# A change to a kernel

A Trainium2 kernel in Tile. Each change is traced through the code before it is run; then its result is given, and at the end why.

## The inputs

From the reference program:

~~~python
D_MODEL = 1024
BATCH = 1
SEQ = 512
DEPTH = 2
N_A_LAYERS = max(1, DEPTH // 2)
N_B_LAYERS = DEPTH - N_A_LAYERS
SSM_GROUP = 16
SSM_GROUPS = D_MODEL // SSM_GROUP
SSM_STATE = 64
STEP_MIN = 1e-3
STEP_MAX = 1e-1
N_HEADS = 16
QK_NOPE_DIM = 64
QK_ROPE_DIM = 32
QK_DIM = QK_NOPE_DIM + QK_ROPE_DIM
V_DIM = 64
Q_LORA_RANK = 384
KV_LORA_RANK = 256
ROPE_THETA = 10000.0
Q_BLOCK = 128
D_FF = -(-8 * D_MODEL // (3 * 256)) * 256
EPS = 1e-6
NEG_INF = -1e30
kernel_name = 'yoco_s5_mla_hybrid'
~~~

The reference program's inputs, by name, type and shape:

~~~text
x: float32 [1, 512, 1024]
positions: int32 [1, 512]
mix_norm: float32 [2, 1024]
ffn_norm: float32 [2, 1024]
ffn_w_gate_up: float32 [2, 1024, 5632]
ffn_w_down: float32 [2, 2816, 1024]
ssm_w_in: float32 [1, 1024, 1024]
ssm_lambda_re: float32 [1, 64, 64]
ssm_lambda_im: float32 [1, 64, 64]
ssm_log_step: float32 [1, 64]
ssm_b_re: float32 [1, 64, 64, 16]
ssm_b_im: float32 [1, 64, 64, 16]
ssm_c_re: float32 [1, 64, 16, 64]
ssm_c_im: float32 [1, 64, 16, 64]
ssm_d: float32 [1, 1024]
ssm_w_glu: float32 [1, 1024, 2048]
kv_in_norm: float32 [1024]
mla_w_kv_a: float32 [1024, 288]
mla_kv_a_norm: float32 [256]
mla_w_kv_b: float32 [256, 2048]
mla_k_nope_norm: float32 [64]
mla_k_rope_norm: float32 [32]
mla_w_q_a: float32 [1, 1024, 384]
mla_q_a_norm: float32 [1, 384]
mla_w_q_b: float32 [1, 384, 1536]
mla_q_nope_norm: float32 [1, 64]
mla_q_rope_norm: float32 [1, 32]
mla_w_o: float32 [1, 1024, 1024]
~~~

## The kernel

This version passes the check below. Parts that the changes do not touch are left out, as marked.

~~~python
from contextlib import ExitStack
import numpy as np
import concourse.bass as bass
from concourse import mybir
F32 = mybir.dt.float32
F32R = mybir.dt.float32r
BF16 = mybir.dt.bfloat16
I32 = mybir.dt.int32
AF = mybir.ActivationFunctionType
ALU = mybir.AluOpType
AX = mybir.AxisListType
PSUM = bass.MemoryType.PSUM
P = 128
D = 1024
S = 512
KD = D // P
DFF = 2816
KF = DFF // P
T = 4
C = S // T
NPAIR = 32
NCT = 8
PPC = NPAIR // NCT
H = 16
RQ = 384
RKV = 256
EPS = 1e-6
MAGIC = 12582912.0
LOG2E = 1.4426950408889634
PI = float(np.float32(np.pi))
def _round12(v):
    m, e = np.frexp(np.float64(v))
    return float(np.ldexp(np.round(m * 4096.0) / 4096.0, e))
INV1 = _round12(1.0 / (2.0 * np.pi))
INV2 = _round12(1.0 / (2.0 * np.pi) - INV1)
INV3 = float(np.float32(1.0 / (2.0 * np.pi) - INV1 - INV2))
LN2H = _round12(np.log(2.0))
LN2L = float(np.float32(np.log(2.0) - LN2H))
TWO_PI_DOWN = float(np.nextafter(np.float32(2.0 * np.pi), np.float32(0.0)))
TWO_PI_SAFE = TWO_PI_DOWN * (1.0 - 2.0 ** -22)
def const_table():
    p = np.arange(P)
    cols = {}
    cols["ident"] = np.eye(P)
    cols["kvec"] = np.broadcast_to(np.concatenate([np.arange(16), 16 * np.arange(8)]), (P, 24))
    cols["rep"] = np.zeros((P, T, P))
    for i in range(T):
        for r in range(32):
            cols["rep"][r, i, i * 32 + r] = 1.0
    cols["rep"] = cols["rep"].reshape(P, T * P)
    cols["g2mask"] = np.stack([((p // 16) % 2) == g2 for g2 in range(2)], axis=1)
    cols["kdelta"] = (p[:, None] % 16) == np.arange(16)[None, :]
    cols["causal"] = np.where(np.arange(P)[None, :] <= p[:, None], 0.0, -1e30)
    inv = np.float32(10000.0) ** (-np.arange(0, 32, 2, dtype=np.float32) / np.float32(32))
    cols["invfreq"] = np.broadcast_to(inv, (P, 16))
    cols["ones"] = np.ones((P, P))
    off, at, parts = {}, 0, []
    for n, a in cols.items():
        off[n] = (at, at + a.shape[1])
        at += a.shape[1]
        parts.append(np.asarray(a, np.float32))
    return np.concatenate(parts, axis=1), off
_CONST, _COFF = const_table()
TCARGS = {"schedule_with_timeline_sim": True}
class Trunk:
    def __init__(self, ctx, tc, a):
        self.ctx, self.tc, self.nc, self.a = ctx, tc, tc.nc, a
        nc = self.nc
        self.const = ctx.enter_context(tc.tile_pool(name="const", bufs=1))
        self.wp = ctx.enter_context(tc.tile_pool(name="wp", bufs=1))
        self.ct = self.const.tile([P, _CONST.shape[1]], F32, name="ctab")
        self.sm = self.const.tile([P, a["smalls"].shape[1]], F32, name="smalls")
        self.x = self.const.tile([P, KD, S], F32, name="x")
        self.hp = ctx.enter_context(tc.tile_pool(name="hp", bufs=1))
        self.eps = self.const.tile([P, 1], F32, name="eps")
        nc.vector.memset(self.eps, EPS)
        self.halfpi = self.const.tile([P, 1], F32, name="halfpi")
        nc.vector.memset(self.halfpi, float(np.pi / 2))
    def c(self, n):
        lo, hi = _COFF[n]
        return self.ct[:, lo:hi]
    def s(self, n):
        lo, hi = self.soff[n]
        return self.sm[:, lo:hi]
    def banks(self, st, **tags):
        self.psp = st.enter_context(self.tc.tile_pool(name="psp", bufs=1, space=PSUM))
        self.nb = tags
    def ps(self, tag="ps"):
        return self.psp.tile([P, 512], F32, name="ps_" + tag, tag=tag, bufs=self.nb[tag])
    def weights(self, src, shape, gain=None):
        nc = self.nc
        cols = int(np.prod(shape))
        w = self.wp.tile([P, 1024], F32, name="w", bufs=2)[:, :cols]
        wh = self.wp.tile([P, 1024], F32R, name="wh", bufs=3)[:, :cols]
        wl = self.wp.tile([P, 1024], F32R, name="wl", bufs=3)[:, :cols]
        nc.sync.dma_start(out=w, in_=src)
        if gain is not None:
            m = cols // gain.shape[1]
            wv = w.rearrange("p (k m) -> p k m", m=m)
            nc.gpsimd.tensor_tensor(out=wv, in0=wv, in1=gain.unsqueeze(2).broadcast_to([P, gain.shape[1], m]), op=ALU.mult)
        nc.scalar.activation(out=wh, in_=w, func=AF.Copy)
        nc.vector.tensor_tensor(out=wl, in0=w, in1=wh.bitcast(F32), op=ALU.subtract)
        if len(shape) > 1:
            names = "abcd"[:len(shape)]
            pat = f"p ({' '.join(names)}) -> p {' '.join(names)}"
            kw = {n: d for n, d in zip(names, shape)}
            wh, wl = wh.rearrange(pat, **kw), wl.rearrange(pat, **kw)
        return wh, wl
    def mm3(self, out, lhs, rhs, start, stop):
        nc = self.nc
        (lh, ll), (rh, rl) = lhs, rhs
        nc.tensor.matmul(out=out, lhsT=lh, rhs=rh, start=start, stop=False)
        nc.tensor.matmul(out=out, lhsT=lh, rhs=rl, start=False, stop=False)
        nc.tensor.matmul(out=out, lhsT=ll, rhs=rh, start=False, stop=stop)
    def products(self, outs, ws, hs, split=False):
        n = len(hs)
        for ks in ((range(n - 1), range(n - 1, n)) if split else (range(n),)):
            for out, w in zip(outs, ws):
                for k in ks:
                    self.mm3(out, (w[0][:, k], w[1][:, k]), hs[k], k == 0, k == n - 1)
    def split(self, hi, lo, src, gain=None):
        nc = self.nc
        if gain is None:
            nc.scalar.activation(out=hi, in_=src, func=AF.Copy)
            nc.vector.tensor_tensor(out=lo, in0=src, in1=hi.bitcast(F32), op=ALU.subtract)
        else:
            nc.scalar.activation(out=hi, in_=src, func=AF.Copy, scale=gain)
            nc.vector.scalar_tensor_tensor(out=lo, in0=src, scalar=gain, in1=hi.bitcast(F32), op0=ALU.mult, op1=ALU.subtract)
    def rsqrt(self, pool, out, src, scale, tag):
        v = self.nc.vector
        shp = list(out.shape)
        x = pool.tile(shp, F32, name=tag + "x")
        t = pool.tile(shp, F32, name=tag + "t")
        y = pool.tile(shp, I32, name=tag + "y")
        v.tensor_scalar(out=x, in0=src, scalar1=scale, scalar2=EPS, op0=ALU.mult, op1=ALU.add)
        v.tensor_scalar(out=y, in0=x.bitcast(I32), scalar1=-0.5, scalar2=1597463007.0, op0=ALU.mult, op1=ALU.add)
        y = y.bitcast(F32)
        for k in range(3):
            v.tensor_tensor(out=t, in0=y, in1=x, op=ALU.mult)
            v.scalar_tensor_tensor(out=t, in0=t, scalar=-0.5, in1=y, op0=ALU.mult, op1=ALU.mult)
            v.scalar_tensor_tensor(out=out if k == 2 else y, in0=t, scalar=1.5, in1=y, op0=ALU.add, op1=ALU.mult)
    def round_off(self, out, src, scale=1.0):
        v = self.nc.vector
        v.tensor_scalar(out=out, in0=src, scalar1=scale, scalar2=MAGIC, op0=ALU.mult, op1=ALU.add)
        v.tensor_scalar(out=out, in0=out, scalar1=-MAGIC, scalar2=None, op0=ALU.add)
    def exp_exact(self, pool, out, src, tag):
        v = self.nc.vector
        shp = list(out.shape)
        x = pool.tile(shp, F32, name=tag + "x")
        n = pool.tile(shp, F32, name=tag + "n")
        r = pool.tile(shp, F32, name=tag + "r")
        q = pool.tile(shp, F32, name=tag + "q")
        e = pool.tile(shp, I32, name=tag + "e")
        v.tensor_scalar(out=x, in0=src, scalar1=-87.0, scalar2=88.0, op0=ALU.max, op1=ALU.min)
        self.round_off(n, x, LOG2E)
        v.scalar_tensor_tensor(out=r, in0=n, scalar=-LN2H, in1=x, op0=ALU.mult, op1=ALU.add)
        v.scalar_tensor_tensor(out=r, in0=n, scalar=-LN2L, in1=r, op0=ALU.mult, op1=ALU.add)
        cs = [1.0 / 5040, 1.0 / 720, 1.0 / 120, 1.0 / 24, 1.0 / 6, 0.5, 1.0]
        v.tensor_scalar(out=q, in0=r, scalar1=cs[0], scalar2=None, op0=ALU.mult)
        for cc in cs[1:]:
            v.scalar_tensor_tensor(out=q, in0=q, scalar=cc, in1=r, op0=ALU.add, op1=ALU.mult)
        v.tensor_scalar(out=e, in0=n, scalar1=127.0, scalar2=8388608.0, op0=ALU.add, op1=ALU.mult)
        v.scalar_tensor_tensor(out=out, in0=q, scalar=1.0, in1=e.bitcast(F32), op0=ALU.add, op1=ALU.mult)
    def turns(self, pool, x, tag):
        v = self.nc.vector
        shp = list(x.shape)
        xh = pool.tile(shp, F32R, name=tag + "xh")
        xl = pool.tile(shp, F32, name=tag + "xl")
        f = pool.tile(shp, F32, name=tag + "f")
        n = pool.tile(shp, F32, name=tag + "n")
        s = pool.tile(shp, F32, name=tag + "s")
        v.tensor_copy(out=xh, in_=x)
        xf = xh.bitcast(F32)
        v.tensor_tensor(out=xl, in0=x, in1=xf, op=ALU.subtract)
        v.tensor_scalar(out=f, in0=xf, scalar1=INV1, scalar2=None, op0=ALU.mult)
        self.round_off(n, f)
        v.tensor_tensor(out=f, in0=f, in1=n, op=ALU.subtract)
        v.tensor_scalar(out=s, in0=xl, scalar1=INV2, scalar2=None, op0=ALU.mult)
        for y, k in ((xf, INV3), (xl, INV1), (xf, INV2)):
            v.scalar_tensor_tensor(out=s, in0=y, scalar=k, in1=s, op0=ALU.mult, op1=ALU.add)
        p = pool.tile(shp, F32, name=tag + "p")
        v.tensor_tensor(out=p, in0=f, in1=s, op=ALU.add)
        self.round_off(n, p)
        v.tensor_tensor(out=p, in0=f, in1=n, op=ALU.subtract)
        v.tensor_tensor(out=p, in0=p, in1=s, op=ALU.add)
        return f, s, p
    def sincos(self, sin, cos, turns):
        nc = self.nc
        nc.scalar.activation(out=sin, in_=turns, func=AF.Sin, scale=TWO_PI_SAFE)
        nc.scalar.activation(out=turns, in_=turns, func=AF.Abs)
        nc.scalar.activation(out=cos, in_=turns, func=AF.Sin, scale=-TWO_PI_SAFE, bias=self.halfpi)
    def load(self):
        nc, a = self.nc, self.a
        nc.sync.dma_start(out=self.sm, in_=a["smalls"])
    def pair(self, k, name):
        return [self.hp.tile([P, S], F32R, name=f"{name}{x}{k}", tag=f"h{x}{k}") for x in "hl"]
    def sumsq(self, k, src=None, acc=None, n="acc"):
        nc = self.nc
        if k == 0:
            acc = self.hp.tile([P, S], F32, name=n)
            nc.scalar.activation(out=acc, in_=self.x[:, k, :] if src is None else src, func=AF.Square)
            return acc
        sq = self.hp.tile([P, S], F32, name="sq", bufs=2)
        nc.scalar.activation(out=sq, in_=self.x[:, k, :] if src is None else src, func=AF.Square)
        nc.gpsimd.tensor_tensor(out=acc, in0=acc, in1=sq, op=ALU.add)
        return acc
    def normed(self, gain, name):
        hs, acc = [], None
        for k in range(KD):
            h = self.pair(k, name)
            self.split(h[0], h[1], self.x[:, k], None if gain is None else self.s(gain)[:, k:k + 1])
            acc = self.sumsq(k, acc=acc)
            hs.append(h)
        return hs, acc
    def s5(self):
        tc, nc, a = self.tc, self.nc, self.a
        with ExitStack() as st:
            self.banks(st, x=4, g=4)
            zp = st.enter_context(tc.tile_pool(name="s5z", bufs=1))
            with ExitStack() as inner:
                zs, gps = self.s5_core(inner, zp)
            for m in range(KD):
                if m >= 2:
                    gps = []
                    for gsel in range(2):
                        w = self.weights(a["w_glu"][2 * m + gsel], (KD, P))
                        ps = self.ps("x")
                        for k in range(KD):
                            self.mm3(ps, (w[0][:, k], w[1][:, k]), zs[k], k == 0, k == KD - 1)
                        gps.append(ps)
                val, gate = gps[2 * m:2 * m + 2] if m < 2 else gps
                sg = self.hp.tile([P, S], F32, name="sg", tag="sq", bufs=2)
                nc.scalar.activation(out=sg, in_=gate, func=AF.Sigmoid)
                nc.vector.tensor_tensor(out=sg, in0=val, in1=sg, op=ALU.mult)
                nc.vector.tensor_tensor(out=self.x[:, m], in0=self.x[:, m], in1=sg, op=ALU.add)
    def s5_core(self, st, zp):
        tc, nc, a = self.tc, self.nc, self.a
        v, g = nc.vector, nc.gpsimd
        sp = st.enter_context(tc.tile_pool(name="s5s", bufs=1))
        hs = []
        w_in = {0: [self.weights(a["w_in"][0], (4, 256))]}
        for k in range(KD):
            nc.sync.dma_start(out=self.x[:, k, :], in_=a["xT"][:, k, :])
            if k == 3:
                w_in[0].append(self.weights(a["w_in"][1], (4, 256)))
        w_in[1] = [self.weights(a["w_in"][2 + hf], (4, 256)) for hf in range(2)]
        nc.scalar.dma_start(out=self.ct, in_=a["consts"])
        bcs_ = {}
        def load_bc(t):
            bcs_[t] = sp.tile([P, PPC, 4, 16], F32, name="bc", bufs=3)
            nc.sync.dma_start(out=bcs_[t], in_=a["ssm_bc"][t])
        for t in range(3):
            load_bc(t)
        for k in range(KD):
            h = [z.rearrange("p (i c) -> p i c", i=T) for z in self.pair(k, "s")]
            self.split(h[0], h[1], self.x[:, k].rearrange("p (c i) -> p i c", i=T), self.s("mix0")[:, k:k + 1])
            hs.append(h)
        cp = st.enter_context(tc.tile_pool(name="s5c", bufs=2))
        sqs = []
        for k in range(KD):
            sqs.append(cp.tile([P, S], F32, name="xsq", tag=("ra", "rb", "rc", "rd")[k % 4]))
            nc.scalar.activation(out=sqs[k], in_=self.x[:, k], func=AF.Square)
        def t32(n, *more):
            return sp.tile([P, NPAIR, *more], F32, name=n)
        def tt(out, x, y, op, eng=v):
            eng.tensor_tensor(out=out, in0=x, in1=y, op=op)
        M_, A_, S_ = ALU.mult, ALU.add, ALU.subtract
        lr, li = self.s("lam_re"), self.s("lam_im")
        step = t32("step")
        self.exp_exact(sp, step, self.s("log_step"), "e")
        th, ls, dr = t32("th"), sp.tile([P, 2, NPAIR], F32, name="ls"), sp.tile([P, 2, NPAIR], F32, name="dr")
        tt(th, li, step, M_)
        tt(ls[:, 0], lr, step, M_)
        v.tensor_scalar(out=ls[:, 1], in0=ls[:, 0], scalar1=float(T), scalar2=None, op0=M_)
        self.exp_exact(sp, dr.rearrange("p a b -> p (a b)"), ls.rearrange("p a b -> p (a b)"), "d")
        decay, rho = dr[:, 0], dr[:, 1]
        f1, s1, ph = self.turns(sp, th, "t")
        F4, n1 = t32("F4"), t32("n1")
        v.tensor_scalar(out=F4, in0=f1, scalar1=float(T), scalar2=None, op0=M_)
        self.round_off(n1, F4)
        tt(F4, F4, n1, S_)
        v.tensor_scalar(out=s1, in0=s1, scalar1=float(T), scalar2=None, op0=M_)
        phi = t32("phi")
        tt(phi, F4, s1, A_)
        phh = sp.tile([P, NPAIR], F32R, name="phh")
        phl = t32("phl")
        v.tensor_copy(out=phh, in_=phi)
        phf = phh.bitcast(F32)
        tt(phl, F4, phf, S_)
        tt(phl, phl, s1, A_)
        sn, cs = t32("sn"), t32("cs")
        bsn, bcs = t32("bsn", 24), t32("bcs", 24)
        self.sincos(sn, cs, ph)
        Ar, Ai, Gr, Gi = t32("Ar", T + 1), t32("Ai", T + 1), t32("Gr", T), t32("Gi", T)
        g.memset(Ar[:, :, 0:1], 1.0)
        g.memset(Ai[:, :, 0:1], 0.0)
        tt(Ar[:, :, 1], decay, cs, M_)
        tt(Ai[:, :, 1], decay, sn, M_)
        mm = cp.tile([P, 4, NPAIR, T], F32, name="mm", tag="W", bufs=1)
        mm = [mm[:, j] for j in range(4)]
        def cmul(orr, oi, ar, ai, br, bi):
            n = orr.shape[2]
            q = [m[:, :, 0:n] for m in mm]
            tt(q[0], ar, br, M_)
            tt(q[1], ai, bi, M_)
            tt(q[2], ar, bi, M_, g)
            tt(q[3], ai, br, M_, g)
            tt(orr, q[0], q[1], S_)
            tt(oi, q[2], q[3], A_, g)
        def bT(x, n):
            return x.broadcast_to([P, NPAIR, n])
        cmul(Ar[:, :, 2:3], Ai[:, :, 2:3], Ar[:, :, 1:2], Ai[:, :, 1:2], Ar[:, :, 1:2], Ai[:, :, 1:2])
        cmul(Ar[:, :, 3:5], Ai[:, :, 3:5], bT(Ar[:, :, 2:3], 2), bT(Ai[:, :, 2:3], 2), Ar[:, :, 1:3], Ai[:, :, 1:3])
# ... lines 314 to 326 left out
        DI = sp.tile([P, NPAIR, 16], F32, name="DI")
        tt(DI[0:32], self.s("dskip")[0:32].unsqueeze(2).broadcast_to([32, NPAIR, 16]),
           self.c("kdelta")[0:32].unsqueeze(1).broadcast_to([32, NPAIR, 16]), M_, g)
        NB = 2
        Wbd = [sp.tile([P, PPC, 2, T, 2, 16], F32, name=f"Wbd{i}") for i in range(NB)]
        Obd = [sp.tile([P, PPC, 2, T, 2, 16], F32, name=f"Obd{i}") for i in range(NB)]
        Kp = [sp.tile([P, PPC, 2 * T - 1, 16], F32, name=f"Kp{i}") for i in range(NB)]
        Xr = [sp.tile([P, PPC, C], F32, name=f"Xr{i}") for i in range(NB)]
        Xi = [sp.tile([P, PPC, C], F32, name=f"Xi{i}") for i in range(NB)]
# ... lines 336 to 343 left out
        def project(half, tag="x"):
            q, i2 = divmod(half, 2)
            if q not in w_in:
                w_in[q] = [self.weights(a["w_in"][2 * q + hf], (4, 256)) for hf in range(2)]
            if i2 == 0:
                Us[q] = cp.tile([P, 2 * PPC, T, 2, 16], F32, name="U")
            ups = self.ps(tag)
            for j in range(2):
                for k in range(KD):
                    w = w_in[q][k // 4]
                    i = 2 * i2 + j
                    self.mm3(ups[:, j * 256:(j + 1) * 256], (hs[k][0][:, i, :], hs[k][1][:, i, :]),
                             (w[0][:, k % 4, :], w[1][:, k % 4, :]), k == 0, k == KD - 1)
            halves[half] = ups
        def evacuate(half):
            q, i2 = divmod(half, 2)
            ups = halves.pop(half)
            for j in range(2):
                i = 2 * i2 + j
                nc.scalar.activation(out=Us[q][:, :, T - 1 - i, :, :], in_=ups[:, j * 256:(j + 1) * 256].rearrange("p (a b k) -> p a b k", a=8, b=2),
                                     func=AF.Copy, scale=rs[:, i:i + 1])
        def coefs(t):
            pr = slice(t * PPC, (t + 1) * PPC)
            b = t % NB
            bc = bcs_.pop(t)
            if t + 3 < NCT:
                load_bc(t + 3)
            B0, B1, C0, C1 = (bc[:, :, j, :] for j in range(4))
            def bb(x, n):
                return x.unsqueeze(2).broadcast_to([P, PPC, n, 16])
            def gg(x, n):
                return x[:, pr, :].unsqueeze(3).broadcast_to([P, PPC, n, 16])
            W = cp.tile([P, PPC, 2, T, 16], F32, name="W", bufs=1)
            for c, (x, y, op) in enumerate(((B0, B1, S_), (B1, B0, A_))):
                ma = cp.tile([P, PPC, T, 16], F32, name="wa", tag="ea")
                mb = cp.tile([P, PPC, T, 16], F32, name="wb", tag="eb")
# ... lines 380 to 382 left out
            E = cp.tile([P, PPC, 2, T + 1, 16], F32, name="E")
            ea = cp.tile([P, PPC, T + 1, 16], F32, name="ea")
            eb = cp.tile([P, PPC, T + 1, 16], F32, name="eb")
# ... lines 386 to 388 left out
            ea2 = cp.tile([P, PPC, T + 1, 16], F32, name="ea")
            eb2 = cp.tile([P, PPC, T + 1, 16], F32, name="eb")
# ... lines 391 to 399 left out
        def base():
            for hf in range(2):
                hs16 = slice(16 * hf, 16 * hf + 16)
                rt, ru, rv, rw = (cp.tile([P, 16, 24], F32, name="tab" + n, tag=n) for n in ("ra", "rb", "rc", "rd"))
                kb = self.c("kvec").unsqueeze(1).broadcast_to([P, 16, 24])
                def b24(x):
                    return x[:, hs16].unsqueeze(2).broadcast_to([P, 16, 24])
                tt(ru, kb, b24(phi), M_)
                tt(rv, kb, b24(phl), M_, g)
# ... lines 409 to 413 left out
        def rotor(t):
            pr = slice(t * PPC, (t + 1) * PPC)
            Sn = cp.tile([P, PPC, C], F32, name="Sn")
            Cs = cp.tile([P, PPC, C], F32, name="Cs")
            t1 = cp.tile([P, PPC, C], F32, name="t1", tag="ra")
            t2 = cp.tile([P, PPC, C], F32, name="t2", tag="rc")
            def lo16(x):
                return x[:, pr, 0:16].unsqueeze(2).broadcast_to([P, PPC, 8, 16])
            def hi16(x):
                return x[:, pr, 16:24].unsqueeze(3).broadcast_to([P, PPC, 8, 16])
            for o, x, y in ((Cs, bcs, bcs), (t1, bsn, bsn), (Sn, bsn, bcs), (t2, bcs, bsn)):
                tt(o.rearrange("p a (b c) -> p a b c", b=8), lo16(x), hi16(y), M_)
# ... lines 426 to 428 left out
        def spread(t):
            for g2 in range(2):
                h = slice(64 * g2, 64 * g2 + 64)
                for c in range(2):
                    nc.scalar.activation(out=Obd[t % NB][h, :, c, :, g2, :], in_=coef[t]["E"][h, :, c, 1:, :], func=AF.Copy)
        def taps(t):
            pr = slice(t * PPC, (t + 1) * PPC)
            b = t % NB
            E = coef[t]["E"]
# ... lines 438 to 446 left out
        def turn_w(t):
            WT = []
            for c in range(2):
                ps_w = self.ps("x")
                for pp in range(PPC):
                    nc.tensor.transpose(out=ps_w[:, pp * P:(pp + 1) * P], in_=Wbd[t % NB][:, pp, c].rearrange("p a b c -> p (a b c)"), identity=ident)
                w = cp.tile([P, PPC, P], F32, name=f"WT{c}", bufs=1)
                nc.scalar.activation(out=w.rearrange("p a b -> p (a b)"), in_=ps_w, func=AF.Copy)
                WT.append(w)
            coef[t]["WT"] = WT
        def toeplitz(t):
            tps = self.ps("x")
            for j in range(T):
                nc.tensor.matmul(out=tps[:, 0:256], lhsT=self.c("rep")[0:32, j * P:(j + 1) * P],
                                 rhs=Kp[t % NB][0:32, :, j:j + T, :].rearrange("p a b c -> p a (b c)"),
                                 start=j == 0, stop=j == T - 1)
            Tb = cp.tile([P, PPC, T, 2, 16], F32, name="Tb")
            for g2 in range(2):
                for hf in range(2):
                    nc.scalar.activation(out=Tb[:, :, 2 * hf:2 * hf + 2, g2, :],
                                         in_=tps[:, 0:256].rearrange("p (a b c) -> p a b c", a=PPC, b=T)[:, :, 2 * hf:2 * hf + 2, :],
                                         func=AF.Copy, scale=self.c("g2mask")[:, g2:g2 + 1])
            coef[t]["Tb"] = Tb
        def turn_u(t):
            uT = cp.tile([P, PPC, C], F32, name="uT")
            ps_u = self.ps("x")
            for pp in range(PPC):
                nc.tensor.transpose(out=ps_u[:, pp * C:(pp + 1) * C],
                                    in_=Us[t // 2][:, (t % 2) * PPC + pp].rearrange("p a b c -> p (a b c)"), identity=ident)
            nc.scalar.activation(out=uT.rearrange("p a b -> p (a b)"), in_=ps_u, func=AF.Copy)
            states[t] = uT
        def scan(t):
            b = t % NB
            Sn, Cs, WT, uT = coef[t]["Sn"], coef[t]["Cs"], coef[t]["WT"], states[t]
            V = []
            for c in range(2):
                ps_v = self.ps("x")
                for pp in range(PPC):
                    nc.tensor.matmul(out=ps_v[:, pp * C:(pp + 1) * C], lhsT=WT[c][:, pp], rhs=uT[:, pp], start=True, stop=True)
                V.append(ps_v.rearrange("p (a b) -> p a b", a=PPC))
            ra, rb, rc, rd = (cp.tile([P, PPC, C], F32, name=n) for n in ("ra", "rb", "rc", "rd"))
            tt(ra, V[0], Cs, M_)
# ... lines 489 to 501 left out
            tt(rb[:, :, :n], rc[:, :, :n], Sn[:, :, :n], M_)
            tt(rd[:, :, :n], rc[:, :, :n], Cs[:, :, :n], M_)
            tt(xr, xr, rb[:, :, :n], S_, g)
            tt(xi, xi, rd[:, :, :n], A_, g)
        def outputs(t):
            b = t % NB
            Tb, uT = coef[t]["Tb"], states[t]
            ps_y = self.ps("x")
            for pp in range(PPC):
                o = ps_y[:, pp * P:(pp + 1) * P]
                nc.tensor.matmul(out=o, lhsT=uT[:, pp], rhs=Tb[:, pp].rearrange("p a b c -> p (a b c)"), start=True, stop=False)
                nc.tensor.matmul(out=o, lhsT=Xr[b][:, pp], rhs=Obd[b][:, pp, 0].rearrange("p a b c -> p (a b c)"), start=False, stop=False)
                nc.tensor.matmul(out=o, lhsT=Xi[b][:, pp], rhs=Obd[b][:, pp, 1].rearrange("p a b c -> p (a b c)"), start=False, stop=True)
            Y = cp.tile([P, T, PPC, 32], F32, name="Y", bufs=1)
            nc.scalar.activation(out=Y.rearrange("p j a k -> p a j k"), in_=ps_y.rearrange("p (a j k) -> p a j k", a=PPC, j=T),
                                 func=AF.Gelu_apprx_tanh)
            states[t] = Y
        def turn_y(t):
            Y = states[t]
            ps_z = self.ps("x")
            for j in range(T):
                nc.tensor.transpose(out=ps_z[:, j * C:(j + 1) * C], in_=Y[:, j].rearrange("p a k -> p (a k)"), identity=ident)
            z = [zp.tile([P, S], F32R, name=f"z{x}{t}") for x in "hl"] if t < 2 else self.pair(t - 2, "z")
            self.split(*[y.rearrange("p (c j) -> p c j", j=T) for y in z], ps_z.rearrange("p (j c) -> p c j", j=T))
            zs.append(z)
        def partial(k):
            if k == 0:
                gps.extend(self.ps("g") for _ in range(4))
            w = self.weights(a["w_glu4"][k], (4, P))
            for m in range(4):
                self.mm3(gps[m], (w[0][:, m], w[1][:, m]), zs[k], k == 0, k == KD - 1)
        project(0)
        project(1)
        for k in range(1, 5):
            tt(sqs[0], sqs[0], sqs[k], A_, g)
        for k in range(6, 8):
            tt(sqs[5], sqs[5], sqs[k], A_)
        rps = self.ps("g")
        for i in range(T):
            for k in (0, 5):
                nc.tensor.matmul(out=rps[:, i:i + 1], lhsT=sqs[k].rearrange("p (c i) -> p i c", i=T)[:, i], rhs=self.c("ones")[:, 0:1],
                                 start=k == 0, stop=k == 5)
        rs = sp.tile([P, T], F32, name="rs")
        self.rsqrt(sp, rs, rps[:, 0:T], 1.0 / D, "n")
        evacuate(0)
        evacuate(1)
        for half in (2, 3):
            project(half)
            evacuate(half)
        coefs(0)
        spread(0)
        turn_u(0)
        taps(0)
        turn_w(0)
        base()
        rotor(0)
        scan(0)
        coefs(1)
        spread(1)
        taps(1)
        turn_w(1)
        toeplitz(0)
        project(4, "g")
        toeplitz(1)
        project(5, "g")
        coefs(2)
        for t in range(NCT):
            if t + 1 < NCT:
                turn_u(t + 1)
            if t < 2:
                evacuate(2 * t + 4)
                evacuate(2 * t + 5)
            if t + 2 < NCT:
                taps(t + 2)
            if t + 1 < NCT:
                rotor(t + 1)
                scan(t + 1)
            if t + 2 < NCT:
                turn_w(t + 2)
            if t == 0:
                project(6)
            outputs(t)
            if t + 2 < NCT:
                toeplitz(t + 2)
            if t == 0:
                project(7)
            if t > 0:
                partial(t - 1)
            turn_y(t)
            if t + 2 < NCT:
                spread(t + 2)
            if t + 3 < NCT:
                coefs(t + 3)
        partial(NCT - 1)
        return zs, gps
    def ffn(self, l, out=None):
        tc, nc, a = self.tc, self.nc, self.a
        v = nc.vector
        wgu, wd = a[f"w_gu{l}"], a[f"w_down{l}"]
        with ExitStack() as st:
            self.banks(st, ps=8)
            fp = st.enter_context(tc.tile_pool(name=f"ffn{l}", bufs=1))
            ah = [fp.tile([P, S], F32R, name=f"ah{k}") for k in range(KF)]
            al = [fp.tile([P, S], F32R, name=f"al{k}") for k in range(KF)]
            hs, acc = self.normed(f"ffn{l}", "f")
            rstd = fp.tile([P, S], F32, name="rstd")
            for j in range(KF):
                ws = [self.weights(wgu[2 * j + half], (KD, P)) for half in range(2)]
                pss = [self.ps() for half in range(2)]
                self.products(pss, ws, hs, split=j == 0)
                if j == 0:
                    sp = self.ps()
                    nc.tensor.matmul(out=sp, lhsT=self.c("ones"), rhs=acc, start=True, stop=True)
                    with tc.tile_pool(name=f"fr{l}", bufs=1) as rp:
                        self.rsqrt(rp, rstd, sp, 1.0 / D, "fr")
                    tp = st.enter_context(tc.tile_pool(name=f"ft{l}", bufs=2))
                gt = tp.tile([P, S], F32, name="gt")
                sg = tp.tile([P, S], F32, name="sg")
                v.tensor_tensor(out=gt, in0=pss[0], in1=rstd, op=ALU.mult)
                nc.scalar.activation(out=sg, in_=gt, func=AF.Silu)
                ut = tp.tile([P, S], F32, name="ut")
                v.tensor_tensor(out=ut, in0=pss[1], in1=rstd, op=ALU.mult)
                v.tensor_tensor(out=ut, in0=ut, in1=sg, op=ALU.mult)
                self.split(ah[j], al[j], ut)
            for m in range(KD):
                ps = self.ps()
                for part, (k0, k1) in enumerate(((0, 8), (8, 16), (16, KF))):
                    w = self.weights(wd[m, :, k0 * P:k1 * P], (k1 - k0, P))
                    for k in range(k0, k1):
                        self.mm3(ps, (w[0][:, k - k0], w[1][:, k - k0]), (ah[k], al[k]), k == 0, k == KF - 1)
                for c in (slice(0, S),) if out is None or m < KD - 1 else (slice(0, S // 2), slice(S // 2, S)):
                    v.tensor_tensor(out=self.x[:, m, c], in0=self.x[:, m, c], in1=ps[:, c], op=ALU.add)
                    if out is not None:
                        nc.sync.dma_start(out=out[:, m, c], in_=self.x[:, m, c])
    def mla(self):
        tc, nc, a = self.tc, self.nc, self.a
        v, g = nc.vector, nc.gpsimd
        M_, A_, S_ = ALU.mult, ALU.add, ALU.subtract
        ident = self.c("ident")
        def tt(out, x, y, op, eng=v):
            eng.tensor_tensor(out=out, in0=x, in1=y, op=op)
        with ExitStack() as st:
            self.banks(st, s=3, pt=2, po=1, a=2)
            hs, acc = self.normed(None, "m")
            lp = st.enter_context(tc.tile_pool(name="mlal", bufs=1))
            self.qp = st.enter_context(tc.tile_pool(name="mlaq", bufs=2))
            ip = st.enter_context(tc.tile_pool(name="mlai", bufs=1))
            pos = ip.tile([P, 4], I32, name="pos")
            nc.scalar.dma_start(out=pos, in_=a["positions"])
            posf = ip.tile([P, 4], F32, name="posf")
            v.tensor_copy(out=posf, in_=pos)
            ang = ip.tile([P, 4, 16], F32, name="ang")
            tt(ang, posf.unsqueeze(2).broadcast_to([P, 4, 16]), self.c("invfreq").unsqueeze(1).broadcast_to([P, 4, 16]), M_)
            _, _, ph = self.turns(ip, ang, "a")
            sn = ip.tile([P, 4, 16], F32, name="sn")
            cs = ip.tile([P, 4, 16], F32, name="cs")
            self.sincos(sn, cs, ph)
            tabs = {}
            for w in ("q", "k"):
                gn = self.s(w + "rope")
                for n, tab, half in (("c1", cs, 0), ("s2", sn, 1), ("s1", sn, 0), ("c2", cs, 1)):
                    z = lp.tile([P, 4, 16], F32, name=f"rt{w}{n}")
                    tt(z, tab, gn[:, 16 * half:16 * half + 16].unsqueeze(1).broadcast_to([P, 4, 16]), M_)
                    tabs[w, n] = z
            maskb = lp.tile([P, P], BF16, name="maskb")
            identb = lp.tile([P, P], BF16, name="identb")
            g.tensor_copy(out=maskb, in_=self.c("causal"))
            g.tensor_copy(out=identb, in_=ident)
            low = {}
            sacc = {}
            kr_raw = ip.tile([32, S], F32, name="krraw")
            specs = [(n, m) for n, nt in (("kr", 1), ("kv", 2), ("q", 3)) for m in range(nt)]
            for group in (specs[:2], *([z] for z in specs[2:])):
                ws = [self.weights(a["w_" + n + "_a"][m], (KD, 32 if n == "kr" else P), self.s("mix1" if n == "q" else "kvin")) for n, m in group]
                pss = [self.ps("a") for _ in group]
                self.products([ps[0:32] if n == "kr" else ps for ps, (n, m) in zip(pss, group)], ws, hs, len(group) > 1)
                for ps, (n, m) in zip(pss, group):
                    if n == "kr":
                        nc.scalar.activation(out=kr_raw, in_=ps[0:32], func=AF.Copy)
                        continue
                    ch = lp.tile([P, S], F32R, name=f"{n}h{m}")
                    cl = lp.tile([P, S], F32R, name=f"{n}l{m}")
                    self.split(ch, cl, ps, self.s(n + "a")[:, m:m + 1])
                    low.setdefault(n, []).append((ch, cl))
                    sacc[n] = self.sumsq(m, ps, sacc.get(n), n + "acc")
            def columns(z):
                cps = self.ps("s")
                for b in range(4):
                    nc.tensor.matmul(out=cps[:, b:b + 1], lhsT=z[:, b * P:(b + 1) * P], rhs=self.c("ones")[:, 0:1], start=True, stop=True)
                return cps[:, 0:4]
            rs = lp.tile([P, 4], F32, name="rs")
            self.rsqrt(ip, rs, columns(acc), 1.0 / D, "r1")
            rs2 = ip.tile([P, 4], F32, name="rs2")
            tt(rs2, rs, rs, M_)
            tf = lp.tile([P, 3, 4], F32, name="tf")
            tfs = lp.tile([P, 3, 4], F32, name="tfs")
            for j, (n, dim) in enumerate((("kv", RKV), ("q", RQ))):
                tr = ip.tile([P, 4], F32, name="tr" + n)
                v.scalar_tensor_tensor(out=tr, in0=columns(sacc[n]), scalar=1.0 / dim, in1=rs2, op0=M_, op1=M_)
                self.rsqrt(ip, tr, tr, 1.0, "r" + n)
                tt(tf[:, j], tr, rs, M_)
                if j == 1:
                    v.tensor_copy(out=tf[:, 2], in_=tf[:, 1])
                for i, hd in ((0, 64),) if j == 0 else ((1, 64), (2, 32)):
                    v.scalar_tensor_tensor(out=tfs[:, i], in0=tf[:, j], scalar=1.0 / hd, in1=tf[:, j], op0=M_, op1=M_)
            v.tensor_scalar(out=tf[:, 1:3], in0=tf[:, 1:3], scalar1=96.0 ** -0.5, scalar2=None, op0=M_)
            kps = self.ps("s")
            for b in range(4):
                nc.tensor.transpose(out=kps[:, 32 * b:32 * b + 32], in_=kr_raw[:, b * P:(b + 1) * P], identity=ident[0:32, 0:32])
            kr = ip.tile([P, 4, 32], F32, name="kr")
            v.tensor_copy(out=kr.rearrange("p a b -> p (a b)"), in_=kps[:, 0:128])
            krs = ip.tile([P, 4, 32], F32, name="krs")
            tt(krs, kr, kr, M_)
            kss = ip.tile([P, 4], F32, name="kss")
            v.reduce_sum(out=kss, in_=krs, axis=AX.X)
            v.scalar_tensor_tensor(out=kss, in0=kss, scalar=1.0 / 32, in1=rs2, op0=M_, op1=M_)
            ksr = ip.tile([P, 4], F32, name="ksr")
            self.rsqrt(ip, ksr, kss, 1.0, "r3")
            tt(ksr, ksr, rs, M_)
            tt(kr, kr, ksr.unsqueeze(2).broadcast_to([P, 4, 32]), M_)
            krot = lp.tile([P, 4, 32], F32, name="krot")
            t1 = ip.tile([P, 4, 16], F32, name="t1")
            t2 = ip.tile([P, 4, 16], F32, name="t2")
# ... lines 725 to 731 left out
    def attention(self, low, krot, tabs, tf, tfs, maskb, identb):
        tc, nc, a = self.tc, self.nc, self.a
        v, g = nc.vector, nc.gpsimd
        M_, A_, S_ = ALU.mult, ALU.add, ALU.subtract
        ident = self.c("ident")
        def tt(out, x, y, op, eng=v):
            eng.tensor_tensor(out=out, in0=x, in1=y, op=op)
# ... lines 739 to 741 left out
        def open_quarter(qt):
            wkv = self.weights(a["w_kv_b"][qt], (2, 512))
            wq = [self.weights(a["w_q_b"][qt, :, 384 * k:384 * (k + n)], (n, 384)) for k, n in ((0, 2), (2, 1))]
            Kt = qp.tile([P, 4, 4, 96], F32, name="Kt")
            Qt = qp.tile([P, 4, 4, 96], F32, name="Qt")
            Vt = qp.tile([P, 4, 2, 192], F32, name="Vt", bufs=3)
            ss = qp.tile([P, 3, 4, 4], F32, name="ss")
            g.memset(Vt[:, :, :, 64:128], 0.0)
            g.tensor_copy(out=Kt[:, :, :, 64:96], in_=krot.unsqueeze(2).broadcast_to([P, 4, 4, 32]))
            quarters[qt] = (wkv, wq, Kt, Qt, Vt, ss)
        def proj_kv(qt, b):
# ... lines 753 to 761 left out
            sq = qp.tile([P, 4, 64], F32, name="sqk")
            tt(sq, Kt[:, b, :, 0:64], Kt[:, b, :, 0:64], M_, g)
            v.reduce_sum(out=ss[:, 0, b], in_=sq, axis=AX.X)
        def proj_q(qt, b):
            wkv, wq, Kt, Qt, Vt, ss = quarters[qt]
            tk = slice(b * P, (b + 1) * P)
            pq = self.ps("a")[:, 0:384]
            for k, (ch, cl) in enumerate(low["q"]):
                self.mm3(pq, (ch[:, tk], cl[:, tk]), tuple(z[:, k % 2] for z in wq[k // 2]), k == 0, k == 2)
            pq3 = pq.rearrange("p (h d) -> p h d", h=4)
            nc.scalar.activation(out=Qt[:, b], in_=pq3, func=AF.Copy)
            sq2 = qp.tile([P, 4, 96], F32, name="sqq")
            nc.scalar.activation(out=sq2, in_=Qt[:, b], func=AF.Square)
            v.reduce_sum(out=ss[:, 1, b], in_=sq2[:, :, 0:64], axis=AX.X)
            v.reduce_sum(out=ss[:, 2, b], in_=sq2[:, :, 64:96], axis=AX.X)
        def close_quarter(qt):
            wkv, wq, Kt, Qt, Vt, ss = quarters[qt]
            sc = qp.tile([P, 3, 4, 4], F32, name="sc")
# ... lines 780 to 782 left out
            def bc(j, n):
                return sc[:, j].unsqueeze(3).broadcast_to([P, 4, 4, n])
            tt(Kt[:, :, :, 0:64], Kt[:, :, :, 0:64], bc(0, 64), M_, g)
            tt(Qt[:, :, :, 64:96], Qt[:, :, :, 64:96], bc(2, 32), M_)
            q1, q2 = Qt[:, :, :, 64:80], Qt[:, :, :, 80:96]
            r1, r2, r3, r4 = (qp.tile([P, 4, 4, 16], F32, name=f"rq{j}", bufs=1) for j in range(4))
# ... lines 789 to 793 left out
        def turn(h, w):
            z = quarters[h // 4][3 if w == "q" else 2]
            ps = self.ps("a")
            for b in range(4):
                nc.tensor.transpose(out=ps[0:96, b * P:(b + 1) * P], in_=z[:, b, h % 4, :], identity=ident)
            o = qp.tile([96, S], F32, name=w + "T")
            nc.scalar.activation(out=o, in_=ps[0:96], func=AF.Copy, scale=self.s(w + "nope")[0:96, 0:1])
            heads[h, w] = o
        def scores(h):
            qT, kT = heads[h, "q"], heads[h, "k"]
            mx = qp.tile([P, 4], F32, name="mx")
            sm = qp.tile([P, 4], F32, name="sm")
            pbs = [None] * 4
            b2 = self.ps("s")
            for i in (0, 2, 1, 3):
                n = (i + 1) * P
                bank = b2 if i in (0, 2) else self.ps("s")
                ps = bank[:, 384:512] if i == 0 else bank[:, 0:n]
                nc.tensor.matmul(out=ps, lhsT=qT[:, i * P:n], rhs=kT[:, 0:n], start=True, stop=False)
                nc.tensor.matmul(out=ps[:, i * P:n], lhsT=identb, rhs=maskb, start=False, stop=True)
                m1, s1 = mx[:, i:i + 1], sm[:, i:i + 1]
                v.reduce_max(out=m1, in_=ps, axis=AX.X, negate=True)
                pb = qp.tile([P, n], F32, name=f"p{i}")
# ... lines 817 to 822 left out
        def turn_p(h, kbs, eng):
            bank = self.ps("pt")
            at = 0
            for kb in kbs:
                for i in range(kb, 4):
                    nc.tensor.transpose(out=bank[:, at + (i - kb) * P:at + (i - kb + 1) * P], in_=heads[h, "p"][i][:, kb * P:(kb + 1) * P],
                                        identity=ident)
                at += S - kb * P
            pt = qp.tile([P, at], F32, name=f"pt{kbs[0]}")
            if eng is v:
                v.tensor_copy(out=pt, in_=bank[:, 0:at])
            else:
                nc.scalar.activation(out=pt, in_=bank[:, 0:at], func=AF.Copy)
            at = 0
            for kb in kbs:
                heads[h, "t", kb] = pt[:, at:at + S - kb * P]
                at += S - kb * P
        def values(h):
            Vt = quarters[h // 4][4]
            e, pr = h % 2, (h % 4) // 2
            if e == 0:
                outs[h // 2] = self.ps("po")
            po = outs[h // 2]
            for kb in range(4):
                nc.tensor.matmul(out=po[:, kb * P:], lhsT=Vt[:, kb, pr, 64 * e:64 * e + 128], rhs=heads[h, "t", kb],
                                 start=e == 0 and kb == 0, stop=e == 1 and kb == 3)
            if e == 1:
                j = h // 2
                os.append(self.pair(j, "o"))
                self.split(os[j][0], os[j][1], po)
        open_quarter(0)
        for b in range(4):
# ... lines 855 to 866 left out
        for h in range(H):
            nq, nb = divmod(h + 7, 4)
            if h + 1 < H:
                scores(h + 1)
# ... lines 871 to 876 left out
            turn_p(h, (2,), v)
            if nb == 0 and nq < 4:
                open_quarter(nq)
            if nq < 4:
                proj_kv(nq, nb)
            values(h)
            if nq < 4:
                proj_q(nq, nb)
                if nb == 3:
                    close_quarter(nq)
        for m in range(KD):
            w = self.weights(a["w_o"][m], (KD, P))
            ps = self.ps(("s", "s", "s", "pt", "pt", "a", "a", "s")[m])
            for k in range(KD):
                self.mm3(ps, (w[0][:, k], w[1][:, k]), os[k], k == 0, k == KD - 1)
            tt(self.x[:, m], self.x[:, m], ps, A_)
def kmaj(w, kt=P):
    K, N = w.shape
    return w.reshape(K // kt, kt, N).transpose(1, 0, 2)
def layout(i):
    f = {k: np.asarray(v) for k, v in i.items()}
    o = {"consts": _CONST}
    o["xT"] = f["x"][0].T.reshape(KD, P, S).transpose(1, 0, 2)
    def gn(z):
        return z.reshape(NPAIR, P).T
    sm = {}
    sm["lam_re"] = gn(f["ssm_lambda_re"][0])
# ... lines 904 to 910 left out
    for n in "qk":
        z = f[f"mla_{n}_nope_norm"].reshape(-1)
        sm[n + "nope"] = np.concatenate([z, one, one])[:, None]
        sm[n + "rope"] = np.broadcast_to(f[f"mla_{n}_rope_norm"].reshape(-1), (P, 32))
    off, at, parts = {}, 0, []
    for n, z in sm.items():
        off[n] = (at, at + z.shape[1])
        at += z.shape[1]
        parts.append(z)
    o["smalls"] = np.concatenate(parts, axis=1)
    bc = [f["ssm_b_re"][0], f["ssm_b_im"][0], f["ssm_c_re"][0].transpose(0, 2, 1), f["ssm_c_im"][0].transpose(0, 2, 1)]
# ... lines 922 to 924 left out
    def mslabs(w):
        K, N = w.shape
        return w.reshape(K // P, P, N // P, P).transpose(2, 1, 0, 3).reshape(N // P, P, (K // P) * P)
    g = mslabs(f["ssm_w_glu"][0])
    o["w_glu4"] = np.stack([g[0], g[KD], g[1], g[KD + 1]]).reshape(4, P, KD, P).transpose(2, 1, 0, 3).reshape(KD, P, 4 * P)
# ... lines 930 to 943 left out
    o["w_o"] = mslabs(f["mla_w_o"][0])
    return {n: np.ascontiguousarray(z) for n, z in o.items()}, off
def trunk(tc, a, off, out, stage=3):
    with ExitStack() as ctx:
        t = Trunk(ctx, tc, a)
        t.soff = off
        t.load()
# ... lines 951 to 958 left out
_OUT = (P, KD, S)
def kernel(**inputs):
# ... lines 961 to 965 left out
    args = {n: nc.dram_tensor(n, z.shape, mybir.dt.from_np(z.dtype), kind="ExternalInput").ap() for n, z in arrays.items()}
    out = nc.dram_tensor("out_0", _OUT, F32, kind="ExternalOutput").ap()
# ... lines 968 to 970 left out
    y = r.results[0]["out_0"]
    return np.ascontiguousarray(y.transpose(2, 1, 0).reshape(1, S, D))
~~~

## The check

Each version is built for the chip and then run in the instruction-level simulator with its race detector on. The run must end, and the outputs must be finite and agree with the reference within bounds. A version can fail by a data race, a semaphore race, a deadlock, NaN or inf, wrong values, a read of memory that it has not written, or a refusal by the build. The simulator fills memory that was never written with NaN and refuses most reads of bytes that still belong to an earlier tile. Tile gives a tile its slot at its first write; tiles of one tag take their slots in the order in which the code first writes them, while other ready work may be reordered; a deadlock over slots is found when the kernel is built.

## Change 1, to the kernel above

~~~diff
--- before.py
+++ after.py
@@ -67,6 +67,7 @@
         self.ctx, self.tc, self.nc, self.a = ctx, tc, tc.nc, a
         nc = self.nc
         self.const = ctx.enter_context(tc.tile_pool(name="const", bufs=1))
+        self.psp = ctx.enter_context(tc.tile_pool(name="psp", bufs=1, space=PSUM))
         self.wp = ctx.enter_context(tc.tile_pool(name="wp", bufs=1))
         self.ct = self.const.tile([P, _CONST.shape[1]], F32, name="ctab")
         self.sm = self.const.tile([P, a["smalls"].shape[1]], F32, name="smalls")
@@ -82,11 +83,16 @@
     def s(self, n):
         lo, hi = self.soff[n]
         return self.sm[:, lo:hi]
-    def banks(self, st, **tags):
-        self.psp = st.enter_context(self.tc.tile_pool(name="psp", bufs=1, space=PSUM))
-        self.nb = tags
+    def banks(self, **tags):
+        at = 0
+        self.nb = {}
+        for n, k in tags.items():
+            self.nb[n] = list(range(at, at + k))
+            at += k
     def ps(self, tag="ps"):
-        return self.psp.tile([P, 512], F32, name="ps_" + tag, tag=tag, bufs=self.nb[tag])
+        i = self.nb[tag].pop(0)
+        self.nb[tag].append(i)
+        return self.psp.tile([P, 512], F32, name="ps_" + tag, tag=f"bank{i}")
     def weights(self, src, shape, gain=None):
         nc = self.nc
         cols = int(np.prod(shape))
@@ -215,7 +221,7 @@
     def s5(self):
         tc, nc, a = self.tc, self.nc, self.a
         with ExitStack() as st:
-            self.banks(st, x=4, g=4)
+            self.banks(g=4, x=4)
             zp = st.enter_context(tc.tile_pool(name="s5z", bufs=1))
             with ExitStack() as inner:
                 zs, gps = self.s5_core(inner, zp)
@@ -599,7 +605,7 @@
         v = nc.vector
         wgu, wd = a[f"w_gu{l}"], a[f"w_down{l}"]
         with ExitStack() as st:
-            self.banks(st, ps=8)
+            self.banks(ps=8)
             fp = st.enter_context(tc.tile_pool(name=f"ffn{l}", bufs=1))
             ah = [fp.tile([P, S], F32R, name=f"ah{k}") for k in range(KF)]
             al = [fp.tile([P, S], F32R, name=f"al{k}") for k in range(KF)]
@@ -641,7 +647,7 @@
         def tt(out, x, y, op, eng=v):
             eng.tensor_tensor(out=out, in0=x, in1=y, op=op)
         with ExitStack() as st:
-            self.banks(st, s=3, pt=2, po=1, a=2)
+            self.banks(a=2, pt=2, po=1, s=3)
             hs, acc = self.normed(None, "m")
             lp = st.enter_context(tc.tile_pool(name="mlal", bufs=1))
             self.qp = st.enter_context(tc.tile_pool(name="mlaq", bufs=2))
~~~

### Trace

**Step 1. The hunks.**
- `__init__`: one PSUM pool `psp`, bufs=1, is opened on the outer context right after `const`, so it stays open for the whole trunk.
- `banks`: opens no pool. It gives each group a list of consecutive bank numbers.
- `ps`: pops the first number, appends it again, and makes a `[P, 512]` F32 tile with tag `bank{i}`. Each such tag has one slot.
- `s5`: g = 0..3, x = 4..7.
- `ffn`: ps = 0..7.
- `mla`: a = 0,1; pt = 2,3; po = 4; s = 5,6,7.
- Shapes and the operands of the instructions stay the same.

**Step 2. Space and names.** A tile has 512 × 4 = 2048 bytes per partition, one bank. There are eight tags `bank0`..`bank7`, and every group map sums to 8: 4+4, 8, 2+2+1+3. That is 16 KiB per partition, exactly PSUM. `self.psp` now exists before the first `ps`, and `self.nb` is set by `banks` before use. Space closes.

**Step 3. What the rotation alters.** Before, a "x" tile took any free one of four slots. Now its bank is fixed when `ps` is called, and it must wait for the previous tile of that one bank, even if another bank of the group is free. So long-lived tiles matter. In `s5_core` these are the `ups` tiles of `project`, alive until `evacuate`, and the `gps` tiles.

**Step 4. Group g.** `rps` takes bank 0, `project(4, "g")` bank 1, `project(5, "g")` bank 2. At t=1 `partial(0)` takes 3, 0, 1, 2. The readers of banks 1 and 2 are `evacuate(4)` and `evacuate(5)` at t=0. They write `Us[2]`, tag U in `cp` with bufs=2, which needs `Us[0]` free. Its readers are `turn_u(0)` and `turn_u(1)`; the latter precedes the evacuation at t=0. Group g closes on its own.

**Step 5. Group x, by hand, from the printed `self.ps("x")` calls.**
- `project(0..3)`: 4, 5, 6, 7. All four are evacuated before the loop.
- `turn_u(0)`: 4. `turn_w(0)`: 5, 6. `scan(0)`: 7, 4.
- `turn_w(1)`: 5, 6. `toeplitz(0)`: 7. `toeplitz(1)`: 4.
- t=0: `turn_u(1)` 5; `scan(1)` 6, 7; `turn_w(2)` 4, 5; `project(6)` 6; `outputs(0)` 7; `toeplitz(2)` 4; `project(7)` 5; `turn_y(0)` 6.
- t=1: `turn_u(2)` 7; `scan(2)` 4, 5; `turn_w(3)` 6, 7; `outputs(1)` 4; `toeplitz(3)` 5; `turn_y(1)` 6.
- t=2: `turn_u(3)` 7; `scan(3)` 4, 5; and so on.

Parts of `base`, `scan`, `taps`, `rotor` and `coefs` are left out; the count takes the printed calls only.

**Step 6. When do banks 6 and 5 come free?** `turn_y(0)` in bank 6 follows `project(6)`, and `scan(2)` with c=1 in bank 5 follows `project(7)`. The readers of those tiles are `evacuate(6)` and `evacuate(7)`, issued at t=1 by `evacuate(2 * t + 4)` and `evacuate(2 * t + 5)`. That is after `turn_y(0)` in code. Could the scheduler simply lift the evacuations above the blocked transposes? Only if their own inputs and destination are ready.

**Step 7. The destination of those evacuations.** Both write `Us[3]`, made by `cp.tile([P, 2 * PPC, T, 2, 16], F32, name="U")`. U has two slots: q=0 and q=2 share one, q=1 and q=3 the other. `Us[3]` needs every reader of `Us[1]` done. `turn_u(t)` reads `Us[t // 2]`, so the readers are `turn_u(2)` at t=1 and `turn_u(3)` at t=2. Thus `evacuate(6)` and `evacuate(7)` cannot begin before the transposes of `turn_u(3)`. In the version before, this delay is tolerable: two x slots are occupied by projections and two remain for other tiles to go through in turn.

**Step 8. Can `turn_u(3)` reach its bank?** It writes bank 7. The chain of bank 7 is `outputs(0)`, `turn_u(2)`, `turn_w(3)` c=1, `turn_u(3)`. The second `turn_w(3)` tile must be read first, by the activation into `w = cp.tile([P, PPC, P], F32, name=f"WT{c}", bufs=1)`. `WT1` has a single slot, holding the weights of t=2 until `scan(2)` has used `lhsT=WT[c][:, pp]` with c=1. That matmul writes the c=1 `ps_v` tile, which is bank 5 by step 5.

**Step 9. The cycle.**
- `scan(2)` c=1 needs bank 5, held by `project(7)`.
- `project(7)` is released by `evacuate(7)`, which needs the slot of `Us[1]`.
- `Us[1]` is released by `turn_u(3)`, which needs bank 7.
- Bank 7 is held in turn by `turn_w(3)` c=1, released by its copy into `WT1`.
- `WT1` is released by `scan(2)` c=1.

Each edge is a slot held by a tile first written earlier in its tag's order. Reordering ready work cannot cut it, because none of the instructions that wait in it is ready. Could `turn_u(3)` be written in bank 7 before `turn_w(3)`? No: tiles of one tag are first written in code order, and t=1 precedes t=2.

**Step 10. A second path.** `turn_y(0)` waits in bank 6 for `evacuate(6)`, itself waiting for `turn_u(3)`. `Y` has bufs=1, so `outputs(1)` waits for `turn_y(0)` too. `turn_w(3)` c=0 is behind `turn_y(0)` in bank 6. This adds to the blockage and does not release anything.

**Step 11. The remaining phases.** In `ffn`, two tiles per j (and `sp` as a third at j = 0) rotate over eight banks, and their readers come in the same trip. In `scores`, `b2` and the banks for i=1 and i=3 take all three s banks, and each is reduced in its own head. `po` has one bank, evacuated at each odd head before the next even one. `pt` alternates over two banks. In the output projection of `mla`, eight tiles take s,s,s,pt,pt,a,a,s, each read by its own add. The new global pool carries banks between phases with tile-tracked releases, so no unordered access appears in the printed lines. The first matmul of each reused group has `start` set on k=0, and the Trainium skill's PSUM page says this clears the bits over the bank's zero region, so stale bits do no harm.

**Step 12. Weighing.** The fixed rotation makes a closed ring of slot waits in `s5_core`, at t=1 and t=2, on every schedule that keeps tag order. It would be met when the kernel is built. The doubt left is an unseen `ps` call that shifts the rotation. The forecast is a deadlock over slots.

Verdict before the run: it deadlocks (chance of passing: 6 in 100).

### Result

The version deadlocked.

~~~text
DeadlockException: Deadlock detected!
Tile U_1000 (needed by I-1170, InstActivation from kernel.py::369) is waiting for a slot of tag 'U' (without tag= or offset=, a tile's tag is its name) of pool 's5c' (bufs=2); all of that tag's slots are held by U_459, U_773.
Tile Cs_1504 (needed by I-1507, InstTensorTensor from kernel.py::272) is waiting for a slot of tag 'Cs' (without tag= or offset=, a tile's tag is its name) of pool 's5c' (bufs=2); all of that tag's slots are held by Cs_1186, Cs_1348.
Tile Sn_1503 (needed by I-1509, InstTensorTensor from kernel.py::272) is waiting for a slot of tag 'Sn' (without tag= or offset=, a tile's tag is its name) of pool 's5c' (bufs=2); all of that tag's slots are held by Sn_1185, Sn_1347.
Tile ps_x_1124 (needed by I-1125, InstMatmult from kernel.py::529) is waiting for a slot of tag 'bank5' of pool 'psp' (bufs=1); all of that tag's slots are held by ps_x_1001.
Tile E_1472 (needed by I-1477, InstTensorTensor from kernel.py::272) is waiting for a slot of tag 'E' (without tag= or offset=, a tile's tag is its name) of pool 's5c' (bufs=2); all of that tag's slots are held by E_1150, E_1316.
Tile ps_x_1195 (needed by I-1196, InstMatmult from kernel.py::491) is waiting for a slot of tag 'bank4' of pool 'psp' (bufs=1); all of that tag's slots are held by ps_x_1075.
Tile wb_1619 (needed by I-1621, InstTensorTensor from kernel.py::272) is waiting for a slot of tag 'eb' of pool 's5c' (bufs=2); all of that tag's slots are held by eb_1474, eb_1479.
Tile wa_1618 (needed by I-1620, InstTensorTensor from kernel.py::272) is waiting for a slot of tag 'ea' of pool 's5c' (bufs=2); all of that tag's slots are held by ea_1473, ea_1478.
Tile w_1995 (needed by I-1998, InstDMACopy from kernel.py::102) is waiting for a slot of tag 'w' (without tag= or offset=, a tile's tag is its name) of pool 'wp' (bufs=2); all of that tag's slots are held by w_1742, w_1898.
[cut]
~~~

## Trying a fix

Steps 7 and 9 found it: U_1000 is Us[3], barred by U_459 and U_773. Its two projections, ps_x_1001 in bank5 and ps_x_1075 in bank4, block turn_y(0) (ps_x_1124) and scan(2) (ps_x_1195). The banks lie one lower than step 5 counted, likely by unseen taps tiles.

~~~diff
--- before.py
+++ after.py
@@ -575,7 +575,11 @@
             if t + 1 < NCT:
                 turn_u(t + 1)
-            if t < 2:
-                evacuate(2 * t + 4)
-                evacuate(2 * t + 5)
+            if t == 0:
+                evacuate(4)
+                evacuate(5)
+            if t == 2:
+                for half in (6, 7):
+                    project(half)
+                    evacuate(half)
             if t + 2 < NCT:
                 taps(t + 2)
@@ -585,11 +589,7 @@
             if t + 2 < NCT:
                 turn_w(t + 2)
-            if t == 0:
-                project(6)
             outputs(t)
             if t + 2 < NCT:
                 toeplitz(t + 2)
-            if t == 0:
-                project(7)
             if t > 0:
                 partial(t - 1)
~~~

Us[3] is now written after turn_u(3), the last reader of Us[1], and each projection is evacuated at once, so no x bank waits on later code. Both projections still precede turn_y(2), which reuses the hs slots, and turn_u(6), which reads Us[3]. The three wh and wl slots hold w_in[3] through both projections. No tile is added, so space stays. A second fault in unseen lines or in mla remains possible but less likely. Chance of passing: 87 in 100.

The patched version passed the check.

The run confirms that the build orders the patched version and that the check passes; it was not run on a chip. The patch cures the ring and keeps the fixed rotation, but gives up issuing both projections at t=0. A third U slot is another place, if space allows. "The banks lie one lower" holds for both projections and `turn_y(0)`; `scan(2)` still starts in bank4. The `taps` tiles were a guess at left-out lines.

## Why change 1 failed

A tile waits for a slot of its own tag, and one tag's tiles are first written in code order; the check's text and the message give this rule. With one slot per `bank{i}`, a free bank elsewhere in the group cannot serve a waiting tile. In the passing kernel x was one tag with four slots, so other tiles passed through the two that the projections left.

On a chip. The build stops while the instructions are being ordered, so no program exists and nothing reaches a chip.

The trace in hindsight. The forecast was right. Steps 7 to 9 decided it: `evacuate(6)` and `evacuate(7)` need the slot of `Us[1]`, which `turn_u(3)` frees, behind `turn_w(3)`, `WT1` and `scan(2)`.

Step 5 is false at "`project(6)` 6": the message puts it in bank5. Three further x tiles fit, likely one in each of the left-out parts of `taps(0)`, `taps(1)` and `taps(2)`; `project(7)` is then in bank4, not 5. The other banks that step 5 counts from `turn_w(0)` to `turn_u(2)` are then likely shifted too. Step 6 "`turn_y(0)` in bank 6" and "`scan(2)` with c=1 in bank 5 follows `project(7)`", step 9 "bank 5, held by `project(7)`" and step 10 "waits in bank 6" inherit this: `turn_y(0)` waits in bank5 for `project(6)`, and `scan(2)` first waits in bank4, its c=1 tile following `turn_y(0)` in bank5.

Step 8's chain of bank 7 and step 10's "`turn_w(3)` c=0 is behind `turn_y(0)` in bank 6" are off as well. With one more tile in `taps(3)`, bank7 likely passes from `toeplitz(2)` to `taps(3)`, `turn_w(3)` c=1 and `turn_u(3)`, and `turn_w(3)` c=0 follows `turn_u(2)` in bank6. The printed part of the message shows neither bank7 nor `WT1`, so these links of the ring are inferred from the code. The doubt in step 12 about an unseen `ps` call is settled: the rotation shifts, the ring stays. The patched version passed, which bears out step 11's reading of the remaining phases for this check.

To carry over. When a shared multi-slot tag is split into one-slot tags taken in rotation, list the tiles whose readers wait on another pool's slot. Then follow each next tile of the same tag to see whether the release of that slot lies behind it.
